# Transformer with several attention mixers, feed-forward blocks and PEER expert layers

A Trainium2 kernel in Tile, and a series of changes to it. Each change is traced through the code, then its result is given.

The kernel keeps 256 token rows as two 128-row tiles in `self.x` and runs feed-forward, attention and PEER stages over them. Except for PEER's query projections, the linear stages split fp32 operands into two F32R parts and accumulate three TensorE products in PSUM tiles of tag `mm`, while transposes go through tag `tps`. In PEER, `topk` scores keys per unit, `issue` gathers expert rows on GpSimd, `dot` takes their dot products with `self.x` on VectorE, and `add_up`, 17 passes behind, sums the weighted rows, save some of the last unit's, in the PSUM pair `yp`. The generator `heads` feeds the remaining query projections into the same loop. Data dependences and slot releases order the engines, and the code is written under `tc.manual_schedule()`.

## The inputs

The reference program's inputs, by name, type and shape:

~~~text
x: float32 [1, 256, 1024]
p: float32 [2, 1, 256, 256]
norm_ffn1: float32 [2, 1024]
w_ffn1_gu: float32 [2, 1024, 5632]
w_ffn1_down: float32 [2, 2816, 1024]
norm_mix: float32 [2, 1024]
w_qkv: float32 [1, 1024, 3072]
q_norm: float32 [1, 64]
k_norm: float32 [1, 64]
w_o: float32 [1, 1024, 1024]
w_pool_in: float32 [1, 1024, 1024]
w_pool_grp: float32 [1, 4, 256, 256]
pool_scale: float32 [1, 1024]
norm_ffn2: float32 [2, 1024]
w_ffn2_gu: float32 [2, 1024, 5632]
w_ffn2_down: float32 [2, 2816, 1024]
norm_ple: float32 [2, 1024]
w_ple_gate: float32 [2, 1024, 1024]
w_ple_proj: float32 [2, 256, 1024]
mla_w_in_2: float32 [1, 1024, 704]
mla_q_norm_2: float32 [1, 384]
mla_kv_norm_2: float32 [1, 256]
mla_w_uq_2: float32 [1, 384, 8, 192]
mla_w_ukv_2: float32 [1, 256, 8, 256]
mla_w_o_2: float32 [1, 1024, 1024]
dsa_w_in_2: float32 [1, 1024, 3656]
dsa_w_o_2: float32 [1, 1024, 1024]
peer_w_q_2: float32 [2, 1024, 2048]
peer_sub_keys_2: float32 [2, 2, 8, 128, 128]
peer_w_down_2: float32 [2, 16384, 1024]
peer_w_up_2: float32 [2, 16384, 1024]
ln_gain_2: float32 [2, 2, 1024]
ln_bias_2: float32 [2, 2, 1024]
~~~

## The kernel

This version passes the check below. Parts that the changes do not touch are left out, as marked.

~~~python
from contextlib import ExitStack
import concourse.bass as bass
import concourse.tile as tile
from concourse import mybir
F32 = mybir.dt.float32
F32R = mybir.dt.float32r
U32 = mybir.dt.uint32
AF = mybir.ActivationFunctionType
ALU = mybir.AluOpType
AX = mybir.AxisListType
PSUM = bass.MemoryType.PSUM
S = 256
NT = 2
D = 1024
KD = D // 128
DFF = 2816
PLE = 256
EPS = 1e-6
LN_EPS = 1e-5
ALPHA = 4 ** 0.25
NEG = -1e30
NKEYS = 128
NEXP = NKEYS * NKEYS
TOPK = 16
PH = 8
WCOLS = 1024
NBLK = 29
PQ_AHEAD = 9
UP_LAG = 17
DVE_UNITS = 0
DSA_MORE = 5
TAIL_ORDER = ("s3 X a3 b2 e3 H K G K K K G c2 s4 s5 E K G K L A n3 a4 K K K K e4 K b3 D n4 a5 e5 K D c3 L K b4 D "
              "n5 K D c4 L K D F b5 K D G c5 K D L K L D K G L D G L K L D K D K Y D K D")
ATT_ORDER = ("s0 a0 e0 s1 a1 s2 n0 e1 b0 n1 b1 c0 a2 c1 e2 n2 "
             "s3 a3 b2 e3 c2 s4 s5 n3 a4 e4 b3 n4 a5 e5 c3 b4 n5 c4 b5 c5")
RAW_BUFS = 5
HL_BUFS = 5
OWN = ("tei", "tg", "hg", "isc", "msk", "mx", "kr", "wi")
C_ID = 0
C_TRI = 128
C_ONE = 256
C_SBM = 384
C_CHM = 768
C_IOTA = 1152
C_HALF = C_IOTA + 16
C_END = C_HALF + 2
C_POOL0 = C_END
C_POOL1 = C_POOL0 + 4 * 256
C_ALL = C_POOL1 + 4 * 128
R_END = 2 * (32 + 64)
# ... lines 51 to 70 left out
        b = np.where((d >= 0) & (d < w), np.float32(1.0) / cnt[None, :], np.float32(0.0))
        b = (b - np.eye(256, dtype=np.float32)).astype(np.float32)
        c[:, C_POOL0 + 256 * g:C_POOL0 + 256 * g + 256] = b[:128]
        c[:, C_POOL1 + 128 * g:C_POOL1 + 128 * g + 128] = b[128:, 128:]
    c[:, C_IOTA:C_IOTA + 16] = np.arange(16)
    c[:, C_HALF] = -0.5
    r = []
    for dim in (64, 128):
        inv = np.power(np.float32(10000.0), -np.arange(0, dim, 2, dtype=np.float32) / np.float32(dim)).astype(np.float32)
        ang = (np.arange(S, dtype=np.float32)[:, None] * inv[None, :]).astype(np.float32)
        r += [np.cos(ang), np.sin(ang)]
    return c, np.concatenate(r, axis=1).astype(np.float32)
class Kernel:
    def __init__(self, ctx, tc, args, cst, rope, out):
        self.tc, self.nc, self.a, self.out = tc, tc.nc, args, out
        nc = self.nc
        pool = lambda n, b=1, **k: ctx.enter_context(tc.tile_pool(name=n, bufs=b, **k))
        self.cp = pool("cst")
        self.bp = pool("blk")
        self.wp = pool("wgt")
        self.sp = pool("sml", 3)
        self.pp = pool("psm", 6, space=PSUM)
        self.tp = pool("pst", 2, space=PSUM)
        ctx.enter_context(tc.manual_schedule())
        self.free_blk = list(range(NBLK))
        self.count = 0
        c = self.cp.tile([128, C_END], F32, name="consts")
        self.c, self.cst = c, cst
        self.ident = c[:, C_ID:C_ID + 128]
        self.mhalf = c[:, C_HALF:C_HALF + 1]
        self.x = [self.blk([128, D]) for _ in range(NT)]
        self.gcol = {}
        self.gc = self.cp.tile([128, 16 + 55 + 64], F32, name="gcols")
        rows = [self.blk([16, 128]), self.blk([55, 128]), self.blk([64, 128])]
        ln = lambda n: args[n].rearrange("l (k p) -> (l k) p", p=128)
        nc.sync.dma_start(rows[0].ap, ln("norm_ffn1"))
        nc.sync.dma_start(c[:, :128], cst[:, :128])
        self.plan_all()
        for i in range(2):
            for t in range(NT):
                nc.sync.dma_start(self.x[t].ap[:, 512 * i:512 * i + 512],
                                  args["x"][0, t * 128:(t + 1) * 128, 512 * i:512 * i + 512])
            self.w_load(1)
        for l in range(2):
            self.gcol["norm_ffn1", l] = 8 * l
        r = 0
        for n in ("norm_mix", "norm_ffn2", "norm_ple"):
            nc.gpsimd.dma_start(rows[1].ap[r:r + 16], ln(n))
            for l in range(2):
                self.gcol[n, l] = 16 + r + 8 * l
            r += 16
        for n in ("q_norm", "k_norm"):
            for e in range(2):
# ... lines 124 to 135 left out
        self.rope_t = self.cp.tile([128, NT, R_END], F32, name="rope")
        nc.gpsimd.dma_start(self.rope_t, rope.rearrange("(t p) c -> p t c", p=128))
        def cols(i, c0, n):
            ps = self.pst()
            nc.tensor.transpose(ps[:, :n], rows[i].ap, self.ident[:n, :n])
            nc.vector.tensor_copy(self.gc[:, c0:c0 + n], ps[:, :n])
            self.free(rows[i])
# ... lines 143 to 148 left out
    def blk(self, shape, dt=F32):
        b = Kernel.Blk()
        b.i = self.free_blk.pop(0)
        self.count += 1
        n = 1
        for s in shape[1:]:
            n *= s
        b.ap = self.bp.tile(shape, dt, name=f"b{self.count}", tag=f"blk{b.i}")
        return b
    def free(self, *bs):
        for b in bs:
            if isinstance(b, (list, tuple)):
                self.free(*b)
            else:
                self.free_blk.append(b.i)
    def small(self, shape, tag, dt=F32, bufs=None):
        self.count += 1
        n = 1
        for k in shape[1:]:
            n *= k
        if tag not in OWN:
            tag, bufs = ("s32", 32) if n <= 32 else ("s512", 8)
        return self.sp.tile(shape, dt, name=f"s{self.count}", tag=tag, bufs=bufs)
    def ps(self):
        self.count += 1
        return self.pp.tile([128, 512], F32, name=f"p{self.count}", tag="mm")
    def pst(self):
        self.count += 1
        return self.tp.tile([128, 512], F32, name=f"q{self.count}", tag="tps")
    def plan_all(self):
# ... lines 179 to 208 left out
        self.lin_plan("mla_o", a["mla_w_o_2"][0], n512(D), again=8 - HL_BUFS)
        self.lin_plan(("pq", 0), a["peer_w_q_2"][0], pq, split=False, skip=PQ_AHEAD)
        self.lin_plan("dsa_in", a["dsa_w_in_2"][0], [(3072, 292), (3364, 292)] + n512(3072))
        self.lin_plan("dsa_o", a["dsa_w_o_2"][0], n512(D), again=8 - HL_BUFS)
        self.lin_plan(("pq", 1), a["peer_w_q_2"][1], pq, split=False, skip=PQ_AHEAD)
        self.raw, self.hl, self.hl_blk = {}, {}, {}
        self.pre = {}
        self.n_load = self.n_split = self.n_take = self.n_done = 0
        self.lin_i = 0
        self.w_cap = self.load_cap = len(self.plan)
    def lin_plan(self, name, w, blocks, split=True, skip=0, again=0):
        K = w.shape[0]
# ... lines 221 to 242 left out
    def w_load(self, most=99):
        while most and self.n_load < min(self.n_done + RAW_BUFS, self.load_cap):
# ... lines 245 to 247 left out
            t = self.wp.tile([128, kn, nw], F32, name=f"wr{i}", tag="raw", bufs=RAW_BUFS)
# ... lines 249 to 251 left out
    def w_ahead(self, upto, blocks=False):
        nc = self.nc
        upto = min(upto, len(self.plan))
        while self.n_split < upto:
            i = self.n_split
            self.w_load()
            if i >= self.n_load:
                return
            _, kn, nw, split = self.plan[i]
            if split:
                if blocks:
                    self.hl_blk[i] = [self.blk([128, kn, nw], F32R) for _ in range(2)]
                    h, l = (b.ap for b in self.hl_blk[i])
                else:
                    h = self.wp.tile([128, kn, nw], F32R, name=f"wh{i}", tag="wh", bufs=HL_BUFS)
                    l = self.wp.tile([128, kn, nw], F32R, name=f"wl{i}", tag="wl", bufs=HL_BUFS)
                r = self.raw.pop(i)
                nc.scalar.activation(h, r, AF.Copy)
                nc.vector.tensor_tensor(l, r, h.bitcast(F32), ALU.subtract)
                self.hl[i] = (h, l)
            self.n_split += 1
            self.w_mark()
        self.w_load()
    def w_mark(self):
        while self.n_split < self.n_load and not self.plan[self.n_split][3]:
            self.n_split += 1
        while self.n_done < self.n_split and self.n_done not in self.raw:
            self.n_done += 1
    def w_take(self, i):
        assert i == self.n_take
        self.w_ahead(min(i + HL_BUFS - 1, max(i + 1, self.w_cap)))
        self.n_take += 1
        return self.hl.pop(i)
    def w_drop(self, i):
        self.free(self.hl_blk.pop(i, []))
    def w_take_raw(self, i):
        self.w_load()
        return self.raw[i]
    def w_give_raw(self, i):
        del self.raw[i]
        self.n_take = i + 1
        self.w_mark()
        self.w_load()
    def defer(self, steps, fn):
        self.dq.append([steps, fn])
    def tick(self):
        for d in self.dq:
            d[0] -= 1
        while True:
            due = [d for d in self.dq if d[0] <= 0]
            if not due:
                break
            for d in due:
                self.dq.remove(d)
                d[1]()
    def flush(self):
        while self.dq:
            self.dq.pop(0)[1]()
    def mm(self, p, act, t, hl, k0, kn, nw, last):
        nc = self.nc
        h, l = hl
        for kk in range(kn):
            k = k0 + kk
            ah, al = act(k, t)
            nc.tensor.matmul(p[:, :nw], ah, h[:, kk, :], start=(k == 0), stop=False)
            nc.tensor.matmul(p[:, :nw], ah, l[:, kk, :], start=False, stop=False)
            nc.tensor.matmul(p[:, :nw], al, h[:, kk, :], start=False, stop=(k == last))
            yield
    def linear_pre(self, name, act, evac):
        nm, blocks = self.linears[self.lin_i]
        assert nm == name, (nm, name)
        for n0, nw, groups in blocks:
            last = groups[-1][1] + groups[-1][2] - 1
            for wi, k0, kn in groups:
                while wi not in self.hl:
                    if self.pre_end:
                        return
                    yield
                if n0 not in self.pre:
                    self.pre[n0] = self.ps()
                yield from self.mm(self.pre[n0], act, 0, self.hl[wi], k0, kn, nw, last)
                self.pre[wi, 0] = True
            evac(n0, nw, [self.pre[n0], None], (0,))
    def linear(self, name, act, evac, major=()):
        nm, blocks = self.linears[self.lin_i]
        assert nm == name, (nm, name)
        self.lin_i += 1
        ensure = getattr(act, "ensure", lambda k, t=None: None)
        def mm(wi, t, k0, kn, hl):
            if t or not self.pre.pop((wi, t), False):
                for _ in self.mm(ps[t], act, t, hl, k0, kn, nw, last):
                    pass
        for bi, (n0, nw, groups) in enumerate(blocks):
            whole = n0 in self.pre and all((g[0], 0) in self.pre for g in groups)
            ps = [self.pre.pop(n0, None) or self.ps(), self.ps()]
            last = groups[-1][1] + groups[-1][2] - 1
            if bi in major or bi - len(blocks) in major:
                w0 = groups[0][0]
                assert w0 == self.n_take
                self.w_ahead(w0 + len(groups))
                for t in range(NT):
                    for wi, k0, kn in groups:
                        ensure(k0 + kn, t)
                        mm(wi, t, k0, kn, self.hl[wi])
                        if t == NT - 1:
                            self.n_take += 1
                            del self.hl[wi]
                            self.w_drop(wi)
                            self.w_ahead(self.n_take + HL_BUFS - 1)
                        self.tick()
                    evac(n0, nw, ps, (t,))
                continue
            for wi, k0, kn in groups:
                ensure(k0 + kn)
                hl = self.w_take(wi)
                for t in range(NT):
# ... lines 368 to 376 left out
    def linear_skew(self, name, act, evac):
# ... lines 378 to 383 left out
        w0 = self.n_take
        assert tiles[0][2] == w0 and nt == 8 and HL_BUFS == 5
        again = nt - HL_BUFS
        ps = {}
        def run(t, js):
            n0s = [tiles[j][0] for j in js]
            for i, j in enumerate(js):
                n0, nw, _, k0, kn = tiles[j]
                wi = w0 + (j if t == 0 or j >= again else nt + j)
                first, last = n0 not in n0s[:i], n0 not in n0s[i + 1:]
                act.ensure(KD if t == 0 else k0 + kn, t)
                if t == 0:
                    self.w_ahead(w0 + min(i + HL_BUFS, 2 * i + 3, nt))
# ... lines 397 to 399 left out
                for kk in range(kn):
                    ah, al = act(k0 + kk, t)
                    nc.tensor.matmul(ps[n0][:, :nw], ah, h[:, kk, :], start=first and kk == 0, stop=False)
                    nc.tensor.matmul(ps[n0][:, :nw], ah, l[:, kk, :], start=False, stop=False)
                    nc.tensor.matmul(ps[n0][:, :nw], al, h[:, kk, :], start=False, stop=last and kk == kn - 1)
                if t == 1 or j < again:
                    del self.hl[wi]
                if t == 1:
                    used = js[:i + 1]
                    free = next(k for k, j in enumerate(range(again, nt + 1)) if j not in used)
                    self.w_ahead(w0 + nt + min(free, again))
                self.tick()
                if last:
                    evac(n0, nw, ps.pop(n0), t)
                yield
        yield from run(0, list(range(nt)))
# ... lines 416 to 419 left out
    def linear_T(self, name, act, evac, early):
# ... lines 421 to 423 left out
        self.lin_i += 1
        kc = KD
        raw = {}
        first = {}
        for bi, (_, _, groups) in enumerate(blocks):
            for gi, (wi, _, _) in enumerate(groups):
                if wi is None:
                    first[bi, gi] = early[len(first)]
        def take(bi, gi):
            wi = blocks[bi][2][gi][0]
            if wi is None:
                return first[bi, gi].ap
            if wi not in raw:
                raw[wi] = self.w_take_raw(wi)
            return raw[wi]
        def give(bi, gi):
            wi = blocks[bi][2][gi][0]
            if wi is None:
                self.free(first.pop((bi, gi)))
            else:
                del raw[wi]
                self.w_give_raw(wi)
        def one(hq, t):
            n0, nw, groups = blocks[hq]
            p = self.ps()
            for gi, (wi, k0, kn) in enumerate(groups):
                act.ensure(k0 + kn, t)
                w = take(hq, gi)
                for kk in range(kn):
                    for c in range(2):
                        nc.tensor.matmul(p[:, c * 128:(c + 1) * 128], w[:, kk, c * 128:(c + 1) * 128], act(k0 + kk, t),
                                         start=(k0 + kk == 0 and c == 0), stop=(k0 + kk == kc - 1 and c == 1),
                                         skip_group_check=True)
                    yield 800
            evac(hq, p[:, :256], t)
        def done(hq):
            for gi in range(len(blocks[hq][2])):
                give(hq, gi)
# ... lines 462 to 465 left out
        yield None
        def both(bi):
            n0, nw, groups = blocks[bi]
            nch = nw // 128
            ps = [self.ps() for _ in range(nch // 2)]
            for gi, (wi, k0, kn) in enumerate(groups):
                act.ensure(k0 + kn)
                w = take(bi, gi)
                for c in range(nch):
                    o = ps[c // 2][:, (c % 2) * 256:(c % 2) * 256 + 256]
                    for kk in range(kn):
                        k = k0 + kk
                        nc.tensor.matmul(o, w[:, kk, c * 128:(c + 1) * 128], act(k, None),
                                         start=(k == 0 and c % 2 == 0), stop=(k == kc - 1 and c % 2 == 1),
                                         skip_group_check=True)
                        yield 750
                give(bi, gi)
            for c2 in range(nch // 2):
                evac(n0 // 256 + c2, ps[c2], None)
        for hq in (2, 1, 0):
            yield from one(hq, 1)
            done(hq)
        for bi in range(3, len(blocks)):
            yield from both(bi)
    def split_T(self, nk, gcol=None):
        nb = (nk + 3) // 4
        hb = [self.blk([128, 4, 256], F32R) for _ in range(nb)]
        lb = [self.blk([128, 4, 256], F32R) for _ in range(nb)]
        return hb, lb
    def act_of(self, hl):
        hb, lb = hl
        def act(k, t):
            s = slice(0, 256) if t is None else slice(t * 128, (t + 1) * 128)
            return hb[k // 4].ap[:, k % 4, s], lb[k // 4].ap[:, k % 4, s]
        return act
    def put_split(self, hl, k, src, col=None, t=None):
# ... lines 502 to 506 left out
        if col is None:
            nc.scalar.activation(h, src, AF.Copy)
            nc.vector.tensor_tensor(l, src, h.bitcast(F32), ALU.subtract)
        else:
# ... lines 511 to 513 left out
    def transpose_in(self, srcs, nk, gcol=None):
        hl = self.split_T(nk)
        act = self.act_of(hl)
        act.ensure = self.lazy_T(srcs, nk, lambda k, src: self.put_split(hl, k, src, None if gcol is None else gcol + k))
        act.blocks = hl
        return act
# ... lines 520 to 522 left out
        def ensure(k, t=None):
            while done[0] < min(k, nk):
                k0 = done[0]
                ps = self.pst()
                kn = min(2, nk - k0)
                for kk in range(kn):
                    for t in range(NT):
                        nc.tensor.transpose(ps[:, kk * 256 + t * 128:kk * 256 + (t + 1) * 128],
                                            srcs[t](k0 + kk), self.ident)
                for kk in range(kn):
                    put(k0 + kk, ps[:, kk * 256:(kk + 1) * 256])
                done[0] += kn
# ... lines 535 to 538 left out
        def ensure(k, t=None):
            for tt in range(NT) if t is None else (t,):
                while done[tt] < min(k, KD):
                    k0 = done[tt]
                    ps = self.pst()
                    x = self.x[tt].ap
                    for kk in range(4):
                        nc.tensor.transpose(ps[:, kk * 128:(kk + 1) * 128],
                                            x[:, (k0 + kk) * 128:(k0 + kk + 1) * 128], self.ident)
                    put(tt, k0, ps)
                    done[tt] += 4
# ... lines 550 to 576 left out
        def act(k, t):
            s = slice(0, 256) if t is None else slice(t * 128, (t + 1) * 128)
            return bl[k // 4].ap[:, k % 4, s]
        def put(t, k0, ps):
            self.put_ln(lambda kk: act(k0 + kk, t), ps, k0, ln)
# ... lines 582 to 584 left out
    def x_src(self):
        return [lambda k, x=x: x.ap[:, k * 128:(k + 1) * 128] for x in self.x]
    def x_T(self, gcol=None):
        return self.transpose_in(self.x_src(), KD, gcol)
    def prep_next(self, steps):
        if self.xt_next:
            self.xt = self.x_T(self.xt_next.pop(0))
            act = self.xt
            self.defer(steps, lambda: act.ensure(4))
    def get_xT(self):
        act, self.xt = self.xt, None
        return act
    def lazy(self, fn, steps):
        box = []
        def get():
            if not box:
                box.append(fn())
            return box[0]
# ... lines 603 to 619 left out
    def x_rstd(self):
        return self.rstd([self.x[t].ap for t in range(NT)], D)
# ... lines 622 to 655 left out
        def evac_dn(n0, nw, ps):
            add(n0, nw, ps)
            if n0 == 0 and which == 2:
                self.prep_p()
# ... lines 660 to 669 left out
    def stick(self):
# ... lines 671 to 679 left out
        def norm(j):
# ... lines 681 to 686 left out
            rr = self.rpow(ss.rearrange("p t h -> p (t h)"), 32, "hr", 1.0 / 64, EPS)
            def scale(t):
                v = qkv[j][t].ap.rearrange("p (h d) -> p h d", d=64)
                nc.vector.tensor_tensor(v, v, rr[:, t * 16:(t + 1) * 16, None].to_broadcast([128, 16, 64]), ALU.mult)
# ... lines 691 to 740 left out
        def stage_a2(p):
            zh, m, sp = st[p]
            nc.gpsimd.tensor_tensor(sp.ap, m.ap, sp.ap, ALU.add)
            self.free(m)
            st[p] = [zh, sp]
# ... lines 746 to 787 left out
    def row_bcast(self, ap):
        b = self.blk([128, D])
        self.nc.gpsimd.dma_start(b.ap, bass.AP(tensor=ap.tensor, offset=ap.offset, ap=[[0, 128], [1, D]]))
        return b
# ... lines 792 to 802 left out
        def ensure(kmax):
            while done[0] < min(kmax, KD):
                k = done[0]
                g = k // 2
                p = self.ps()
                us = [u[t].ap[:, k * 128:(k + 1) * 128] for t in range(NT)]
                b0 = pm[0].ap[:, 256 * g:256 * g + 256]
                b1 = pm[1].ap[:, 128 * g:128 * g + 128]
                nc.tensor.matmul(p[:, :256], us[0], b0, start=True, stop=False, skip_group_check=True)
                nc.tensor.matmul(p[:, 128:256], us[1], b1, start=False, stop=True, skip_group_check=True)
                self.put_split(pT, k, p[:, :256])
                done[0] += 1
# ... lines 815 to 834 left out
            def act_g(k, t, g=g):
                return act(2 * g + k, t)
# ... lines 837 to 839 left out
    def load_p(self, i):
        self.pb = [self.blk([128, PLE]) for _ in range(NT)]
        for t in range(NT):
            self.nc.gpsimd.dma_start(self.pb[t].ap, self.a["p"][i, 0, t * 128:(t + 1) * 128, :])
# ... lines 844 to 848 left out
        def go():
            pT.ensure(2)
            self.free(*pb)
# ... lines 852 to 856 left out
        def evac_p(n0, nw, ps):
            for t in range(NT):
                nc.scalar.activation(pr[t].ap[:, n0:n0 + nw], ps[t], AF.Copy)
# ... lines 860 to 875 left out
    def rope(self, dst, src, t, H, dim, eng2=None):
# ... lines 877 to 890 left out
        nc.vector.tensor_tensor(dst[:, :, hd:], tm3, tm2, ALU.add)
    def softmax_heads(self, scores, v, scale, mask):
        nc = self.nc
        items = [(0, 0, 4), (0, 4, 4)] + [(1, h, 2) for h in range(0, 8, 2)]
        hl = [[] for _ in range(NT)]
        st = {}
        def shape(ap, i):
            return ap.rearrange("p (h c) -> p h c", h=items[i][2])
# ... lines 899 to 963 left out
        def round_():
            op = todo.pop(0)
            fns[op[0]](int(op[1:]))
        def act(k, t):
            return hl[t][0].ap[:, k], hl[t][1].ap[:, k]
        def ensure(k, t=None):
            until("c%d" % ((k - 1) // 4 if t == 0 else 2 + (k - 1) // 2))
        def until(op):
            while op in todo:
                round_()
# ... lines 974 to 979 left out
        def ensure(k, t=None):
            while done[0] < min(k, n) + lag:
                fn(done[0])
                done[0] += 1
# ... lines 984 to 1031 left out
    def ln_rows(self, l, i):
        self.lnr = [self.row_bcast(self.a[n][l, i]) for n in ("ln_gain_2", "ln_bias_2")]
    def ln_cols(self, l, i):
        return self.gcol["ln_gain_2", l, i], self.gcol["ln_bias_2", l, i]
# ... lines 1036 to 1062 left out
    def store(self, t, c, n):
        self.nc.sync.dma_start(self.out[0, t * 128:(t + 1) * 128, c:c + n], self.x[t].ap[:, c:c + n])
# ... lines 1065 to 1072 left out
    def ln_done(self):
        self.free(*self.lnr)
        self.lnr = None
    def mla(self):
# ... lines 1077 to 1097 left out
        def rope_k():
            for t in range(NT):
                self.rope(kr[t][:, None, :], h[t].ap[:, None, 640:704], t, 1, 64)
# ... lines 1101 to 1106 left out
        def scaled(t, out, src, r):
            if t == 0:
                nc.scalar.activation(out, src, AF.Copy, scale=r[:, t:t + 1])
            else:
                nc.vector.tensor_scalar(out, src, r[:, t:t + 1], None, op0=ALU.mult)
# ... lines 1112 to 1142 left out
        def scores(t, hh, s, first):
# ... lines 1144 to 1146 left out
            nc.tensor.matmul(s, q, kT[hh // 4].ap[:, hh % 4, kw], start=first, stop=False, skip_group_check=True)
            nc.tensor.matmul(s, r, krz.ap[:, hh % 2, kw], start=False, stop=True, skip_group_check=True)
        oT = self.softmax_heads(scores, lambda hh, t: vb[t].ap[:, hh], 192 ** -0.5, self.c[:, C_CHM:C_CHM + 384])
        self.w_cap = self.n_take + 6
# ... lines 1151 to 1159 left out
    def dsa(self):
        self.pre_end = True
        self.dsa_pre("end")
    def dsa_pre(self, to=None):
# ... lines 1164 to 1168 left out
    def dsa_gen(self):
        nc = self.nc
        xT = self.x_T_ln(self.ln_cols(0, 1))
        ix = [None] * NT
        qT, kT, qi, qiT = [], [], [], []
# ... lines 1174 to 1181 left out
        def idx_rope():
            for t in range(NT):
                self.rope(ki[t][:, None, :], ix[t].ap[:, None, 512:576], t, 1, 64)
                self.rope(qi[t].ap, ix[t].ap[:, :512].rearrange("p (h d) -> p h d", d=64), t, 8, 64)
                nc.vector.tensor_scalar(wi[:, t], ix[t].ap[:, 576:584], 8 ** -0.5 * 64 ** -0.5, None, op0=ALU.mult)
        def idx_head(hh):
            r, z = qiT[0].ap[:, hh // 2], kiz.ap[:, hh % 2]
            p = self.ps()
            nc.tensor.matmul(p[:, :128], r[:, :128], z[:, :128], start=True, stop=True)
            nc.tensor.matmul(p[:, 128:384], r[:, 128:], z, start=True, stop=True)
            rl = self.small([128, 384], "zm")
            nc.scalar.activation(rl, p[:, :384], AF.Relu)
# ... lines 1194 to 1197 left out
        def idx_top(t, i):
            c = cols[t][1]
            nc.vector.max(mx[:, t, i], sc[:, c])
            nc.vector.match_replace(sc[:, c], mx[:, t, i], sc[:, c], -3e38)
            if t == 1 and i == 7:
                nc.vector.tensor_scalar(mask, sc, -2e38, NEG, op0=ALU.is_gt, op1=ALU.mult)
        def evac(n0, nw, ps, ts=(0, 1)):
            j = n0 // D
            for t in ts:
                if n0 % D == 0 and n0 < 3072:
                    qkv[j][t] = self.blk([128, 8, 128])
                if n0 == 3072:
# ... lines 1210 to 1212 left out
                else:
                    dst = ix[t].ap[:, n0 - 3072:n0 - 3072 + nw]
                nc.scalar.activation(dst, ps[t][:, :nw], AF.Copy)
            if 1 not in ts:
                return
            if n0 in (512, D + 512):
# ... lines 1219 to 1240 left out
        for k in (4, 8):
            xT.ensure(k, 0)
            yield
        yield from self.linear_pre("dsa_in", xT, evac)
        yield
        self.ln_rows(0, 1)
# ... lines 1247 to 1252 left out
        def scores(t, hh, s, first):
            q, k = qT[hh // 4].ap[:, hh % 4, 128 * t:128 * t + 128], kT[hh // 4].ap[:, hh % 4, :128 * (t + 1)]
            nc.tensor.matmul(s, q, k, start=first, stop=True, skip_group_check=True)
        oT = self.softmax_heads(scores, lambda hh, t: qkv[2][t].ap[:, hh], 128 ** -0.5, mask)
        self.linear("dsa_in", xT, evac, major=(-1,))
        self.flush()
        self.free(*xT.blocks)
        self.free(ix, qi, qiT, kiz)
        self.peer_prep(1)
        self.attn_out("dsa_o", oT, 1, lambda: self.free(qT, kT), lambda: self.free(qkv[2]))
    def rope_in(self, blks, t):
        n = self.blk([128, 8, 128])
        self.rope(n.ap, blks[t].ap, t, 8, 128)
        self.free(blks[t])
        blks[t] = n
    def peer_prep(self, layer):
# ... lines 1269 to 1276 left out
        def keys_T(s, h0):
            pt = self.pst()
            for hh in range(4):
                nc.tensor.transpose(pt[:, hh * 128:(hh + 1) * 128], sk[s].ap[:, h0 + hh], self.ident)
            nc.scalar.activation(skT[s].ap[:, h0:h0 + 4], pt.rearrange("p (h n) -> p h n", n=128), AF.Copy)
            if h0:
                self.free(sk[s])
        def load():
            tiles = self.early["pq", layer]
            while len(self.wq) < PQ_AHEAD and len(self.free_blk) > 1:
                ap, kn, nw, _ = tiles[len(self.wq)]
                b = self.blk([128, kn, nw])
                nc.sync.dma_start(b.ap, ap)
                self.wq.append(b)
        self.load_wq = load
        for s in range(2):
            for h0 in (0, 4):
                self.defer(3 + 2 * s + h0 // 4, lambda s=s, h0=h0: keys_T(s, h0))
        load()
    def peer_begin(self, layer):
        nc = self.nc
        a = self.a
        xT = self.x_T_plain(self.ln_cols(layer, 0))
        skT, early = self.skT, self.wq
        assert len(early) == PQ_AHEAD
        qT = [self.blk([128, 2, 2, 256]) for _ in range(2)]
        ready = set()
        units = [(t, h) for t in range(NT) for h in range(PH)]
        nu = len(units)
        eidx, best = {}, {}
        io16 = self.c[:, C_IOTA:C_IOTA + 16]
        def topk(u):
            t, h = units[u]
            p = self.ps()
            for s in range(2):
                nc.tensor.matmul(p[:, s * 128:(s + 1) * 128], qT[h // 2].ap[:, h % 2, s, t * 128:(t + 1) * 128],
                                 skT[s].ap[:, h], start=True, stop=True)
            v = self.small([128, 2, 16], "tv")
            ii = self.small([128, 2, 16], "ti", U32)
            sc = self.small([128, 2, 128], "tsc")
            yield
            iff = self.small([128, 2, 16], "tif")
            bv = self.small([128, 16], "tb", bufs=5)
            pos = self.small([128, 16], "tp", U32)
            ei = self.small([128, 16], "tei", U32, bufs=5)
            for s in range(2):
                src = p[:, s * 128:(s + 1) * 128]
                nc.vector.max(v[:, s, :8], src)
                nc.vector.max_index(ii[:, s, :8], v[:, s, :8], src)
                if u:
                    rest(p, v, ii, sc, s)
                    yield
            if u == 0:
                yield
                c8 = self.small([128, 64], "tc8")
                sums(c8, v, ii, iff, slice(0, 8))
                nc.vector.max(bv[:, :8], c8)
                nc.vector.max_index(pos[:, :8], bv[:, :8], c8)
                yield from pick(u, 0, 8, pos, iff, ei, 8)
                for s in range(2):
                    rest(p, v, ii, sc, s)
                yield
            cf = self.small([128, 256], "tc")
            c2 = self.small([128, 256], "tc2")
            sums(cf, v, ii, iff, slice(0, 16))
            if u:
                nc.vector.max(bv[:, :8], cf)
                nc.vector.max_index(pos[:, :8], bv[:, :8], cf)
                yield
            nc.vector.match_replace(c2, bv[:, :8], cf, -3e38)
            nc.vector.max(bv[:, 8:], c2)
            nc.vector.max_index(pos[:, 8:], bv[:, 8:], c2)
            yield
            yield from pick(u, 8 if u == 0 else 0, 16, pos, iff, ei, 16)
            best[u] = bv
            state["topk"] = u + 1
        def rest(p, v, ii, sc, s):
            src = p[:, s * 128:(s + 1) * 128]
            nc.vector.match_replace(sc[:, s], v[:, s, :8], src, -3e38)
            nc.vector.max(v[:, s, 8:], sc[:, s])
            nc.vector.max_index(ii[:, s, 8:], v[:, s, 8:], sc[:, s])
# ... lines 1358 to 1363 left out
        def pick(u, k0, k1, pos, iff, ei, w):
# ... lines 1365 to 1379 left out
            eidx[u] = ei
            state["picked"] = u * TOPK + k1
        def weigh(u, ac):
            bv = best.pop(u)
            m = self.small([128, 4], "tm")
            ge = self.small([128, 16], "tg")
# ... lines 1386 to 1400 left out
        rows = []
        state = {"issued": 0, "topk": 0, "keep": 0, "gen": None, "pe": 0, "more": True, "n": 0, "picked": 0}
        def step_topk(n, upto):
            while n and state["topk"] < min(upto, nu):
                if state["gen"] is None:
                    if units[state["topk"]] not in ready:
                        return
                    state["gen"] = topk(state["topk"])
                n -= 1
                if next(state["gen"], "end") == "end":
                    state["gen"] = None
        def issue():
            while len(self.free_blk) > state["keep"] and state["issued"] < len(seq):
                u, s, k = seq[state["issued"]]
                if u * TOPK + k >= state["picked"]:
                    return
                state["issued"] += 1
                b = self.blk([128, D])
                nc.gpsimd.indirect_dma_start(out=b.ap, out_offset=None, in_=(wd, wu)[s],
                                             in_offset=bass.IndirectOffsetOnAxis(ap=eidx[u][:, k:k + 1], axis=0))
                rows.append(b)
        acs, hg, ys = {}, {}, {}
        def dot(u, k):
            b = rows.pop(0)
            if k == 0:
                acs[u] = self.small([128, 16], "ac", bufs=2)
            nc.vector.scalar_tensor_tensor(b.ap, b.ap, 1.0, self.x[units[u][0]].ap, op0=ALU.mult, op1=ALU.mult,
                                           accum_out=acs[u][:, k:k + 1])
            self.free(b)
            issue()
            if k == TOPK - 1:
                hg[u] = weigh(u, acs.pop(u))
        def add_up(u, k):
            t, h = units[u]
            b = rows.pop(0)
            col = hg[u][:, k:k + 1]
            if h == 0 and k == 0:
                y = self.blk([128, D])
                nc.scalar.activation(y.ap, self.x[t].ap, AF.Copy, scale=ALPHA)
                ys[t] = (y, [self.ps() for _ in range(2)])
            y, yp = ys[t]
            if (u == nu - 1 or u < DVE_UNITS) and k % 3 == 0:
                nc.vector.scalar_tensor_tensor(y.ap, b.ap, col, y.ap, op0=ALU.mult, op1=ALU.add)
            else:
                first = h == 0 and k == (1 if u < DVE_UNITS else 0)
                dg = self.small([128, 128], "dg")
                nc.scalar.activation(dg, self.ident, AF.Copy, scale=col)
                for n in range(2):
                    nc.tensor.matmul(yp[n], dg, b.ap[:, n * 512:(n + 1) * 512],
                                     start=first,
                                     stop=(h == PH - 1 and k == (TOPK - 2 if u == nu - 1 else TOPK - 1)))
            self.free(b)
            issue()
            if h == PH - 1 and k == TOPK - 1:
                st = self.small([128, 2, 6], "lns")
                for n in range(2):
                    s = slice(n * 512, (n + 1) * 512)
                    nc.vector.tensor_tensor(y.ap[:, s], y.ap[:, s], yp[n], ALU.add)
                    nc.vector.bn_stats(st[:, n], y.ap[:, s])
                if u == nu - 1 and layer == 1:
                    self.ln_out(y, st, t)
                else:
                    self.ln_z(y, st, t)
        def evac_q(hq, ps, t):
            if len(qT) == hq // 2:
                qT.append(self.blk([128, 2, 2, 256]))
            c = slice(0, 256) if t is None else slice(t * 128, (t + 1) * 128)
            nc.scalar.activation(qT[hq // 2].ap[:, hq % 2, :, c], ps.rearrange("p (s c) -> p s c", s=2), AF.Copy)
            ready.update([(t, hq)] if t is not None else [(0, hq), (1, hq)])
        heads = self.linear_T(("pq", layer), xT, evac_q, early)
        def run_heads(ns):
            state["pe"] += ns
            while state["pe"] > 0:
                cost = next(heads, "end")
                if cost == "end":
                    if xT.blocks:
                        self.free(*xT.blocks)
                        xT.blocks = []
                    return
                state["pe"] -= cost or 0
        def first_head():
            while next(heads) is not None:
                pass
        def second_head():
            for _ in range(3):
                if state["more"] and next(heads) is None:
                    state["more"] = False
        def x_back(t):
            for k0 in (0, 4):
                ps = self.pst()
                for kk in range(4):
                    nc.tensor.transpose(ps[:, kk * 128:(kk + 1) * 128], xT(k0 + kk, t), self.ident)
                nc.scalar.activation(self.x[t].ap[:, k0 * 128:(k0 + 4) * 128], ps, AF.Copy)
        def choose():
            step_topk(1, 2)
            issue()
        def first_dot():
            if rows:
                dot(0, state["n"])
                state["n"] += 1
        more = list(range(DSA_MORE))
        def main():
            later = -1
            if layer == 0:
                self.load_cap = self.linears[self.lin_i][1][0][2][0][0] + HL_BUFS + DSA_MORE
            for n in range(state["n"], n_all + UP_LAG):
                run_heads(3000 if n < UP_LAG else 1100)
                step_topk(2 if state["topk"] * TOPK < n + 12 else 1, n // TOPK + 3)
                issue()
                if n < n_all:
                    dot(n // TOPK, n % TOPK)
                if n >= UP_LAG:
                    add_up((n - UP_LAG) // TOPK, (n - UP_LAG) % TOPK)
                if n == state["n"] + 4:
                    x_back(1)
                if state["issued"] == len(seq):
                    self.load_cap = len(self.plan)
                if state["topk"] == nu and qT:
                    self.free(skT, qT)
                    qT.clear()
                    if layer == 0:
                        state["keep"] = 5
                    else:
                        self.ln_rows(layer, 1)
                        later = n + 8
                if layer == 1 and n == later:
                    self.ln_affine(0)
                    self.store(0, 0, D)
                if n < n_all // 2 + UP_LAG:
                    state["keep"] = 2 if len(qT) < 4 or n < 2 * TOPK else 1 if n > n_all // 2 - 10 else 0
                if layer == 0:
                    if n == n_all - 24:
                        state["keep"] = 1
                        self.w_ahead(self.n_take + HL_BUFS)
                    if n_all - 24 <= n < n_all:
                        self.dsa_pre()
                    if n == n_all:
                        state["keep"] = 0
                    if state["issued"] == len(seq) and n >= n_all and len(self.free_blk) > 2 and more:
                        more.pop()
                        self.w_ahead(self.n_split + 1, True)
        self.peer_main = main
        return {"X": lambda: xT.ensure(KD, 0), "H": first_head, "K": choose, "G": second_head, "D": first_dot, "A": lambda: x_back(0),
                "Y": lambda: xT.ensure(KD, 1)}
    def peer(self, layer):
        self.flush()
        self.peer_main()
    def run(self, upto=99):
        steps = []
        for i in range(2):
            steps += [lambda i=i: self.ffn(i, 1), self.stick if i == 0 else self.pool_mix,
                      lambda i=i: self.ffn(i, 2), lambda i=i: self.ple(i)]
        steps += [self.mla, lambda: self.peer(0), self.dsa, lambda: self.peer(1)]
        g = self.gcol
        self.dsa_steps, self.pre_end = None, False
        self.xt_next = []
        for i in range(2):
            self.xt_next += [g["norm_ffn1", i], g["norm_mix", i], g["norm_ffn2", i], g["norm_ple", i]]
        self.xt_next.append(None)
        self.xt = self.x_T(self.xt_next.pop(0))
        xt = self.xt
        xt.ensure(2)
        self.w_ahead(1)
# ... lines 1564 to 1576 left out
_INS = ["x", "p", "norm_ffn1", "w_ffn1_gu", "w_ffn1_down", "norm_mix", "w_qkv", "q_norm", "k_norm", "w_o",
# ... lines 1578 to 1581 left out
def build(inputs, upto=99):
    import numpy as np
    import concourse.bacc as bacc
    nc = bacc.Bacc("TRN2", target_bir_lowering=False, num_devices=1)
    arrays, args = {}, {}
    for name in _INS:
        v = np.ascontiguousarray(inputs[name])
        arrays["in_" + name] = v
        args[name] = nc.dram_tensor("in_" + name, v.shape, mybir.dt.from_np(v.dtype), kind="ExternalInput").ap()
    cst, rope = _consts()
    arrays["in_cst"], arrays["in_rope"] = cst, rope
    cst_ap = nc.dram_tensor("in_cst", cst.shape, F32, kind="ExternalInput").ap()
    rope_ap = nc.dram_tensor("in_rope", rope.shape, F32, kind="ExternalInput").ap()
    out = nc.dram_tensor("out_y", (1, S, D), F32, kind="ExternalOutput").ap()
    with tile.TileContext(nc) as tc:
        with ExitStack() as ctx:
            Kernel(ctx, tc, args, cst_ap, rope_ap, out).run(upto)
    return nc, arrays
def kernel(**inputs):
    from concourse.bass_utils import run_bass_kernel_spmd
    nc, arrays = build(inputs)
    r = run_bass_kernel_spmd(nc, [arrays], core_ids=[0])
    return r.results[0]["out_y"]
~~~

## The check

Each version is built for the chip and then run in the instruction-level simulator with its race detector on. The run must end, and the outputs must be finite and agree with the reference within bounds. A version can fail by a data race (a PSUM bank conflict among them), a semaphore race, a deadlock, NaN or inf, wrong values, a read of memory that it has not written, or a refusal by the build. The simulator fills memory that was never written with NaN and refuses most reads of bytes that still belong to an earlier tile. Tile gives a tile its slot at its first write; tiles of one tag take their slots in the order in which the code first writes them, while other ready work may be reordered; a deadlock over slots is found when the kernel is built.

## Change 1, to the kernel above

~~~diff
--- before.py
+++ after.py
@@ -1307,7 +1307,7 @@
         io16 = self.c[:, C_IOTA:C_IOTA + 16]
         def topk(u):
             t, h = units[u]
-            p = self.ps()
+            p = self.pst()
             for s in range(2):
                 nc.tensor.matmul(p[:, s * 128:(s + 1) * 128], qT[h // 2].ap[:, h % 2, s, t * 128:(t + 1) * 128],
                                  skT[s].ap[:, h], start=True, stop=True)
~~~

The change makes `topk` take its score tile `p` from `pst()`, with two slots under tag `tps`, in place of `ps()`, with six under `mm`. Two things are to be checked: whether every `tps` tile first written while `p` is held across the yields of `topk` can get a slot without waiting on later work, and whether `p` keeps its scores until the last `rest` reads them.

`step_topk` keeps one generator in `state["gen"]` and starts the next only after `next(state["gen"], "end")` returns `"end"`, so one `p` at most is open in the two `tps` slots. The other users of `pst()` printed here close inside one call: `x_back` writes four transposes and then issues its `AF.Copy` activation, the `ensure` functions go straight on to `put`, `keys_T` ends its use in an activation, and `cols` in a `tensor_copy`. The second slot passes from each of these tiles to the next on readers that are issued before the next tile's first transpose. None of them needs `rest`.

`p` is [128, 512] F32, which is 2,048 bytes or one bank. Its two matmuls write columns 0–127 and 128–255, both with `start=True, stop=True`. By the Trainium skill's PSUM page, such a start clears status bits over the bank and not data, so the first half survives the second matmul. Transposes issued between the yields land in the other slot's bank. `p`'s slot is released only after its last VectorE reader, the `match_replace` in `rest`, so the scores stay.

Verdict: it passes the check.

Result: the version passed the check.

## Change 2, on top of change 1

This one passes the check and is taken as given; later changes start from it.

~~~diff
--- before.py
+++ after.py
@@ -89,7 +89,8 @@
         self.bp = pool("blk")
         self.wp = pool("wgt")
         self.sp = pool("sml", 3)
-        self.pp = pool("psm", 6, space=PSUM)
+        self.pp = pool("psm", 4, space=PSUM)
+        self.xpp = pool("psx", 1, space=PSUM)
         self.tp = pool("pst", 2, space=PSUM)
         ctx.enter_context(tc.manual_schedule())
         self.free_blk = list(range(NBLK))
@@ -99,6 +100,8 @@
         self.ident = c[:, C_ID:C_ID + 128]
         self.mhalf = c[:, C_HALF:C_HALF + 1]
         self.x = [self.blk([128, D]) for _ in range(NT)]
+        self.xp = self.xpp.tile([128, D], F32, name="xp", tag="xp")
+        self.xp_lent = True
         self.gcol = {}
         self.gc = self.cp.tile([128, 16 + 55 + 64], F32, name="gcols")
         rows = [self.blk([16, 128]), self.blk([55, 128]), self.blk([64, 128])]
@@ -343,7 +346,10 @@
                     pass
         for bi, (n0, nw, groups) in enumerate(blocks):
             whole = n0 in self.pre and all((g[0], 0) in self.pre for g in groups)
-            ps = [self.pre.pop(n0, None) or self.ps(), self.ps()]
+            if self.xp_lent and bi % 2 and n0 not in self.pre:
+                ps = [self.xp[:, t * 512:(t + 1) * 512] for t in range(NT)]
+            else:
+                ps = [self.pre.pop(n0, None) or self.ps(), self.ps()]
             last = groups[-1][1] + groups[-1][2] - 1
             if bi in major or bi - len(blocks) in major:
                 w0 = groups[0][0]
@@ -1424,7 +1430,9 @@
             b = rows.pop(0)
             if k == 0:
                 acs[u] = self.small([128, 16], "ac", bufs=2)
-            nc.vector.scalar_tensor_tensor(b.ap, b.ap, 1.0, self.x[units[u][0]].ap, op0=ALU.mult, op1=ALU.mult,
+            if k == 0 and units[u] == (1, 0):
+                nc.scalar.activation(self.xp, self.x[1].ap, AF.Copy)
+            nc.vector.scalar_tensor_tensor(b.ap, b.ap, 1.0, self.xp, op0=ALU.mult, op1=ALU.mult,
                                            accum_out=acs[u][:, k:k + 1])
             self.free(b)
             issue()
@@ -1435,8 +1443,8 @@
             b = rows.pop(0)
             col = hg[u][:, k:k + 1]
             if h == 0 and k == 0:
-                y = self.blk([128, D])
-                nc.scalar.activation(y.ap, self.x[t].ap, AF.Copy, scale=ALPHA)
+                y = self.x[t]
+                nc.scalar.activation(y.ap, self.xp, AF.Copy, scale=ALPHA)
                 ys[t] = (y, [self.ps() for _ in range(2)])
             y, yp = ys[t]
             if (u == nu - 1 or u < DVE_UNITS) and k % 3 == 0:
@@ -1486,6 +1494,11 @@
                 if state["more"] and next(heads) is None:
                     state["more"] = False
         def x_back(t):
+            if t == 0:
+                self.xp_lent = False
+                for k in range(KD):
+                    nc.tensor.transpose(self.xp[:, k * 128:(k + 1) * 128], xT(k, t), self.ident)
+                return
             for k0 in (0, 4):
                 ps = self.pst()
                 for kk in range(4):
@@ -1509,10 +1522,10 @@
                 issue()
                 if n < n_all:
                     dot(n // TOPK, n % TOPK)
+                if n == state["n"] + 4:
+                    x_back(1)
                 if n >= UP_LAG:
                     add_up((n - UP_LAG) // TOPK, (n - UP_LAG) % TOPK)
-                if n == state["n"] + 4:
-                    x_back(1)
                 if state["issued"] == len(seq):
                     self.load_cap = len(self.plan)
                 if state["topk"] == nu and qT:
@@ -1539,6 +1552,7 @@
                     if state["issued"] == len(seq) and n >= n_all and len(self.free_blk) > 2 and more:
                         more.pop()
                         self.w_ahead(self.n_split + 1, True)
+            self.xp_lent = True
         self.peer_main = main
         return {"X": lambda: xT.ensure(KD, 0), "H": first_head, "K": choose, "G": second_head, "D": first_dot, "A": lambda: x_back(0),
                 "Y": lambda: xT.ensure(KD, 1)}
~~~

## Change 3, on top of change 2

~~~diff
--- before.py
+++ after.py
@@ -102,6 +102,7 @@
         self.x = [self.blk([128, D]) for _ in range(NT)]
         self.xp = self.xpp.tile([128, D], F32, name="xp", tag="xp")
         self.xp_lent = True
+        self.n_ps = 0
         self.gcol = {}
         self.gc = self.cp.tile([128, 16 + 55 + 64], F32, name="gcols")
         rows = [self.blk([16, 128]), self.blk([55, 128]), self.blk([64, 128])]
@@ -346,10 +347,7 @@
                     pass
         for bi, (n0, nw, groups) in enumerate(blocks):
             whole = n0 in self.pre and all((g[0], 0) in self.pre for g in groups)
-            if self.xp_lent and bi % 2 and n0 not in self.pre:
-                ps = [self.xp[:, t * 512:(t + 1) * 512] for t in range(NT)]
-            else:
-                ps = [self.pre.pop(n0, None) or self.ps(), self.ps()]
+            ps = [self.pre.pop(n0, None) or self.ps(), self.ps()]
             last = groups[-1][1] + groups[-1][2] - 1
             if bi in major or bi - len(blocks) in major:
                 w0 = groups[0][0]
~~~

The change makes `linear` take both accumulators from `self.pre` or `ps()` for every block, never from `xp`, and adds a counter `n_ps`. Two things are to be checked: whether the four `mm` slots let each block of `linear` get its pair beside the other live `mm` tiles, and whether the transposes of `x_back(0)` write all of `xp` before `dot` or `add_up` reads it.

`linear` binds `ps` anew for each `bi`, so a block's two tiles are out of its reach when the next pair is first written. Four slots hold two such pairs. The `yp` pair and the tiles of `both` live inside `main`, a plain function that `self.peer_main()` runs to its end, so none is open during `linear`. `linear_pre` evacuates a block before it opens the next `n0`, so it leaves at most one unfinished tile, which `self.pre.pop(n0, None)` later hands over as half of a pair. Tile 1 of the current block, that unfinished tile and `idx_head`'s `p`, read by its Relu in the same call, make three. The slots cover them, as they cover a pair and the one `p` of the `ensure` that calls `put_split(pT, ...)`.

`x_back(0)` runs `for k in range(KD)`, eight transposes of 128 columns, and so writes all 1,024 columns of `xp`. In `TAIL_ORDER` the letter `A` stands before the first `D`, and `add_up` first reads `xp` at n = 17 inside `main`. Each read depends on those transposes. The only other writer is the refill for unit (1, 0), which again covers the whole tile, so no read meets unwritten columns.

Verdict: it passes the check.

Result: the version passed the check.

## Change 4, on top of change 2

~~~diff
--- before.py
+++ after.py
@@ -1552,7 +1552,6 @@
                     if state["issued"] == len(seq) and n >= n_all and len(self.free_blk) > 2 and more:
                         more.pop()
                         self.w_ahead(self.n_split + 1, True)
-            self.xp_lent = True
         self.peer_main = main
         return {"X": lambda: xT.ensure(KD, 0), "H": first_head, "K": choose, "G": second_head, "D": first_dot, "A": lambda: x_back(0),
                 "Y": lambda: xT.ensure(KD, 1)}
~~~

The change removes the assignment that sets `xp_lent` back to True when `main` ends, so after the first `x_back(0)` `linear` takes its accumulators from `self.pre` or `ps()`. Two things are to be checked: whether `dsa_in` finds its pairs among the four `mm` slots beside the other live tiles, and whether layer 1's `x_back(0)` overwrites `xp` only after layer 0's last read of it.

`xp_lent` is read only in `if self.xp_lent and bi % 2 and n0 not in self.pre`, and after layer 0's `x_back(0)` it stays False. `run` lists `peer(0)` before `self.dsa`, so `main` has returned, with both `yp` pairs read by `tensor_tensor(..., yp[n], ALU.add)`, when `self.linear("dsa_in", xT, evac, major=(-1,))` is reached. `linear_pre` has left at most one unfinished tile. Before its block, that tile and one new `ps[1]` are open; at its block it is half the pair; after it, a fresh pair is open. `idx_head` adds one `p` that its Relu reads in the same call. That is three of four slots, and no pair waits for work behind it.

Layer 0 reads `xp` in `dot`, whose last unit is 15, and in the copies into `y` at n = 17 and 145, all issued by the time its `main` ends. Layer 1 gets its keys from `self.peer_prep(1)`, which stands after the `dsa_in` linear, so its `x_back(0)` is later in code. Its transposes are writes ordered behind those reads, and no `linear` touches `xp` between.

Verdict: it passes the check.

Result: the version passed the check.

## Change 5, on top of change 2

~~~diff
--- before.py
+++ after.py
@@ -1313,7 +1313,7 @@
         io16 = self.c[:, C_IOTA:C_IOTA + 16]
         def topk(u):
             t, h = units[u]
-            p = self.pst()
+            p = self.ps()
             for s in range(2):
                 nc.tensor.matmul(p[:, s * 128:(s + 1) * 128], qT[h // 2].ap[:, h % 2, s, t * 128:(t + 1) * 128],
                                  skT[s].ap[:, h], start=True, stop=True)
~~~

The change makes `topk` take its score tile `p` from `ps()`, whose pool `psm` now has four slots, in place of `pst()`. Two things are to be checked: whether `p`, the `yp` pair of `add_up` and the tiles of `heads` fit the four `mm` slots without a circular wait, and whether `mm` tiles first written between the yields of `topk` can proceed before `rest` releases `p`.

`psm` has four slots; `xp` and the two `tps` tiles lie in other pools. `add_up` takes two `mm` tiles for `yp` at n = 17 and keeps them until n = 144. `both` takes `nch // 2`, two for 512 columns, and keeps them for 32 matmuls of cost 750 at 1,100 a pass, some 22 passes. Its five heads cost 60,000 against at most 51,000 granted before n = 17, so it runs while `yp` is open. `dot` moves to a new unit every 16 passes, so `topk` asks for a fifth tile inside a block.

Under `tc.manual_schedule()` TensorE issues its matmuls in the order in which the code writes them. `p`'s first matmul waits for a slot; the block's pair is freed by an `evac` that needs matmuls behind it, and `yp` needs later ones too. The `raw` load from `w_give_raw` and the gathers into blocks wait on readers in the same queue. Nothing moves.

At the second place, `max`, `max_index` and `rest` read only `p` and VectorE results, so a `p` that has a slot is released. This one never gets a slot, and the build deadlocks.

Verdict: it deadlocks.

Result: the version deadlocked.

~~~text
DeadlockException: Deadlock detected!
Tile wr366_10008 (needed by I-10009, InstDMACopy from kernel.py::252) is waiting for a slot of tag 'raw' of pool 'wgt' (bufs=5); all of that tag's slots are held by wr361_8976, wr362_8982, wr363_9710, wr364_9795, wr365_9871.
Tile p899_9988 (needed by I-9989, InstMatmult from kernel.py::1318) is waiting for a slot of tag 'mm' of pool 'psm' (bufs=4); all of that tag's slots are held by p719_9212, p720_9213, p869_9876, p870_9877.
Tile b912_10029 (needed by I-10032, InstDMACopy from kernel.py::1425) is waiting for a slot of tag 'blk19' of pool 'blk' (bufs=1); all of that tag's slots are held by b856_9813.
If the tiles on a line above must be live at the same time, raise bufs= for their tag or give some of them another tag.
  line 1616, in kernel: nc, arrays = build(inputs)
[cut]
~~~
